# A change to a kernel

A Trainium2 kernel in Tile for eight cores. Each change is traced through the code before it is run; then its result is given, and at the end why.

## The inputs

From the reference program:

~~~python
D_MODEL = 2048
BATCH = 1
SEQ = 256
DEPTH = 2
N_HEADS = 32
N_KV_GROUPS = 4
HEADS_PER_GROUP = N_HEADS // N_KV_GROUPS
D_K = 96
D_V = 64
CMP_BLOCK = 32
CMP_STRIDE = 16
CMP_HIDDEN = 256
SLC_BLOCK = 64
N_SLC = 16
WINDOW = 512
Q_BLOCK = 128
N_BUCKETS = 32
MAX_DISTANCE = 128
POOL_WINDOWS = (2, 4, 8, 16)
N_POOL_GROUPS = len(POOL_WINDOWS)
POOL_GROUP = D_MODEL // N_POOL_GROUPS
D_FF = -(-8 * D_MODEL // (3 * 256)) * 256
EPS = 1e-6
NEG_INF = -1e30
FORCE_SCORE = 1e9
N_NSA_LAYERS = (DEPTH + 1) // 2
N_POOL_LAYERS = DEPTH // 2
Q_WIDTH = N_HEADS * D_K
K_WIDTH = N_KV_GROUPS * D_K
V_WIDTH = N_KV_GROUPS * D_V
GATE_WIDTH = 3 * N_HEADS
NSA_SPLITS = (Q_WIDTH, K_WIDTH, V_WIDTH, K_WIDTH, V_WIDTH, K_WIDTH, V_WIDTH, GATE_WIDTH)
NSA_PROJ = sum(NSA_SPLITS)
kernel_name = 'nsa_pool_interleaved_hybrid'
_drawn_inputs = setup_float32
def setup_float32(seed: int = 0) -> dict:
    key = jax.random.key(0)
    ks = jax.random.split(key, 24)
    A, P = N_NSA_LAYERS, N_POOL_LAYERS
    return {
        'x': _normal(ks[0], (BATCH, SEQ, D_MODEL), 1.0),
        'norm_mix': 1.0 + _normal(ks[1], (DEPTH, D_MODEL), 0.02),
        'norm_ffn': 1.0 + _normal(ks[2], (DEPTH, D_MODEL), 0.02),
        'norm_final': 1.0 + _normal(ks[3], (D_MODEL,), 0.02),
        'rel_bias': _normal(ks[4], (N_BUCKETS, N_HEADS), 0.2),
        'nsa_w_in': _normal(ks[5], (A, D_MODEL, NSA_PROJ), D_MODEL ** -0.5),
        'nsa_pos_k': _normal(ks[6], (A, CMP_BLOCK, D_K), 0.1),
        'nsa_pos_v': _normal(ks[7], (A, CMP_BLOCK, D_V), 0.1),
        'nsa_ck_w1': _normal(ks[8], (A, CMP_BLOCK * D_K, CMP_HIDDEN), (CMP_BLOCK * D_K) ** -0.5),
        'nsa_ck_b1': _normal(ks[9], (A, CMP_HIDDEN), 0.01),
        'nsa_ck_w2': _normal(ks[10], (A, CMP_HIDDEN, D_K), CMP_HIDDEN ** -0.5),
        'nsa_cv_w1': _normal(ks[11], (A, CMP_BLOCK * D_V, CMP_HIDDEN), (CMP_BLOCK * D_V) ** -0.5),
        'nsa_cv_b1': _normal(ks[12], (A, CMP_HIDDEN), 0.01),
        'nsa_cv_w2': _normal(ks[13], (A, CMP_HIDDEN, D_V), CMP_HIDDEN ** -0.5),
        'nsa_w_out': _normal(ks[14], (A, N_HEADS * D_V, D_MODEL), (N_HEADS * D_V) ** -0.5),
        'pool_w_in': _normal(ks[15], (P, D_MODEL, D_MODEL), D_MODEL ** -0.5),
        'pool_w_grp': _normal(ks[16], (P, N_POOL_GROUPS, POOL_GROUP, POOL_GROUP), POOL_GROUP ** -0.5),
        'pool_scale': 1.0 + _normal(ks[17], (P, D_MODEL), 0.1),
        'pool_w_out': _normal(ks[18], (P, D_MODEL, D_MODEL), D_MODEL ** -0.5),
        'ffn_w_gu': _normal(ks[19], (DEPTH, D_MODEL, 2 * D_FF), D_MODEL ** -0.5),
        'ffn_w_down': _normal(ks[20], (DEPTH, D_FF, D_MODEL), D_FF ** -0.5),
    }
def setup_float32(seed=0):
    import zlib
    import numpy as np
    out = dict(_drawn_inputs(seed))
    spreads = {}
    factors = {'norm_mix': 3.778,
     'norm_ffn': 2.997,
     'norm_final': 8.66,
     'nsa_pos_k': 8.0,
     'nsa_ck_b1': 25.108,
     'nsa_cv_b1': 32.206,
     'nsa_pos_v': 3.08}
    for name, (base, spread) in spreads.items():
        noise = np.random.default_rng([zlib.crc32(name.encode()), seed]).standard_normal(out[name].shape)
        drawn = base * np.exp(spread * noise) if base else spread * noise
        out[name] = __import__('jax').numpy.asarray(drawn.astype(out[name].dtype))
    for name, factor in factors.items():
        out[name] = (out[name] * factor).astype(out[name].dtype)
    return out
def setup_inputs():
    return {k: jnp.asarray(v).astype(jnp.bfloat16) for k, v in setup_float32(0).items()}
~~~

## The kernel

This version passes the check below.

~~~python
import math
import numpy as np
import ml_dtypes
from concourse import mybir
import concourse.bass as bass
BF = mybir.dt.bfloat16
F32 = mybir.dt.float32
FH = mybir.dt.float16
I32 = mybir.dt.int32
AF = mybir.ActivationFunctionType
OP = mybir.AluOpType
AX = mybir.AxisListType
G8 = [list(range(8))]
EPS = 1e-6
NEG = -1e30
DFF = 5632
FC = 704
def input_shard_spec():
    return {
        "nsa_w_out": (None, ("core_a", "core_b", "hbm"), None),
        "pool_w_in": (None, None, ("core_a", "core_b", "hbm")),
        "ffn_w_down": (None, ("core_a", "core_b", "hbm"), None),
    }
def _bucket(dist):
    n = np.maximum(dist, 0)
    nf = np.maximum(n, 1).astype(np.float32)
    large = 16 + (np.log(nf / np.float32(16)) / np.float32(math.log(8.0)) * np.float32(16)).astype(np.int32)
    large = np.minimum(large, 31)
    return np.where(n < 16, n, large)
def _bf(a):
    return np.ascontiguousarray(a.astype(ml_dtypes.bfloat16))
def _tables():
    d = 255 - np.arange(511)
    e = np.zeros((33, 511), np.float32)
    b = _bucket(d)
    for j in range(511):
        e[32 if d[j] < 0 else b[j], j] = 1.0
    tm = np.zeros((4, 3, 128, 128), np.float32)
    for gi, w in enumerate((2, 4, 8, 16)):
        full = np.zeros((256, 256), np.float32)
        for t in range(256):
            lo = max(t + 1 - w, 0)
            full[lo:t + 1, t] = 1.0 / (t + 1 - lo)
            full[t, t] -= 1.0
        tm[gi, 0] = full[:128, :128]
        tm[gi, 1] = full[128:, 128:]
        tm[gi, 2] = full[:128, 128:]
    rm = np.zeros((8, 128), np.float32)
    for r in range(8):
        rm[r, 16 * r:16 * r + 16] = 1.0
    cm = (np.arange(128) >= 31).astype(np.float32)
    return _bf(e), _bf(tm), rm, cm
def kernel(tc, ins, outs):
    nc = tc.nc
    out = outs[0]
    e_np, tm_np, rm_np, cm_np = _tables()
    e_d = nc.inline_tensor(e_np, "etab")
    id_d = nc.inline_tensor(_bf(np.eye(128, dtype=np.float32)), "identt")
    tm_d = nc.inline_tensor(tm_np, "tmat")
    aid_d = nc.inline_tensor(_bf(np.eye(128, dtype=np.float32)[::-1]), "antident")
    rm_d = nc.inline_tensor(rm_np, "rmask")
    cm_d = nc.inline_tensor(cm_np.reshape(128, 1), "cmask")
    sp = nc.sync.partition_id()
    ap_ = nc.scalar.partition_id()
    gp = nc.gpsimd.partition_id()
    wq = []
    DEP = mybir.DependencyInfo(mybir.DependencyClass.Sync, mybir.DependencyReason.DATA)
    gate = [None]
    win_ = [5]
    def wdma(o, i, gated=False):
        d = nc.sync.dma_start(out=o, in_=i)
        if gated:
            tc.add_manual_dep(d.ins, gate[0].ins.name, DEP, reason="dma after exchange")
        win = win_[0]
        if len(wq) >= win:
            tc.add_manual_dep(d.ins, wq[-win].ins.name, DEP, reason="dma window")
        wq.append(d)
        return d
    w_in = ins["nsa_w_in"][0].rearrange("(k p) c -> p k c", p=128)
    x = ins["x"][0]
    from contextlib import ExitStack
    with ExitStack() as st:
        cst = st.enter_context(tc.sbuf_pool(name="cst", bufs=1))
        act = st.enter_context(tc.sbuf_pool(name="act", bufs=1))
        wts = st.enter_context(tc.sbuf_pool(name="wts", bufs=1))
        tmp = st.enter_context(tc.sbuf_pool(name="tmp", bufs=2))
        ps = st.enter_context(tc.psum_pool(name="ps", bufs=4))
        ps2 = st.enter_context(tc.psum_pool(name="ps2", bufs=2))
        def acc(shape=(128, 512), dt=F32):
            return ps.tile(list(shape), dt, name="acc", tag="acc")
        def mmt(shape=(128, 512), dt=F32):
            return ps2.tile(list(shape), dt, name="mmt", tag="mm")
        def tpt(shape=(128, 512), dt=F32):
            return ps2.tile(list(shape), dt, name="tpt", tag="tp")
        xr = [[None, None], [None, None]]
        for h in range(2):
            for p in range(2):
                xr[h][p] = act.tile([128, 1024], BF, name=f"xr{h}{p}", tag=f"xr{h}{p}", bufs=2)
        for h in range(2):
            for p in range(2):
                wdma(xr[h][p][:], x[h * 128:(h + 1) * 128, p * 1024:(p + 1) * 1024])
        ident = cst.tile([128, 128], BF, name="ident")
        vecs = cst.tile([128, 128], BF, name="vecs")
        posv = cst.tile([32, 64], BF, name="posv")
        et = cst.tile([33, 511], BF, name="et")
        anti = cst.tile([128, 128], BF, name="anti")
        tbl = cst.tile([33, 4], BF, name="tbl")
        rmask = cst.tile([128, 1], F32, name="rmask_t")
        cmask = cst.tile([128, 1], F32, name="cmask_t")
        idh = cst.tile([128, 128], FH, name="idh")
        idf = cst.tile([128, 128], F32, name="idf")
        ones = cst.tile([128, 128], F32, name="ones")
        warm = cst.tile([128, 1], F32, name="warm")
        nc.vector.memset(warm[:], 1.0)
        nc.scalar.activation(warm[:], warm[:], AF.Square)
        nc.vector.memset(vecs[:], 0.0)
        nc.vector.memset(tbl[:], NEG)
        nc.scalar.dma_start(out=ident[:], in_=id_d[:, :])
        nc.scalar.dma_start(out=et[:], in_=e_d[:, :])
        nc.gpsimd.dma_start(out=tbl[0:32, :], in_=ins["rel_bias"][:, bass.ds(gp * 4, 4)])
        nc.gpsimd.dma_start(out=vecs[0:32, :], in_=ins["norm_mix"].rearrange("l (c p) -> (l c) p", p=128))
        nc.gpsimd.dma_start(out=anti[:], in_=aid_d[:, :])
        nc.gpsimd.memset(ones[:], 1.0)
        nc.vector.tensor_copy(idh[:], ident[:])
        nc.gpsimd.tensor_copy(idf[:], ident[:])
        nc.gpsimd.dma_start(out=vecs[32:64, :], in_=ins["norm_ffn"].rearrange("l (c p) -> (l c) p", p=128))
        nc.gpsimd.dma_start(out=vecs[64:68, :], in_=ins["pool_scale"][0].rearrange("(c p) -> c p", p=128)[bass.ds((gp // 2) * 4, 4), :])
        nc.gpsimd.dma_start(out=vecs[68:70, :], in_=ins["nsa_ck_b1"][0].rearrange("(c p) -> c p", p=128))
        nc.gpsimd.dma_start(out=vecs[70:72, :], in_=ins["nsa_cv_b1"][0].rearrange("(c p) -> c p", p=128))
        nc.gpsimd.dma_start(out=vecs[72:104, 0:96], in_=ins["nsa_pos_k"][0])
        nc.gpsimd.dma_start(out=posv[:], in_=ins["nsa_pos_v"][0])
        nc.gpsimd.dma_start(out=rmask[:], in_=rm_d[:, :].rearrange("r p -> p r")[:, bass.ds(gp, 1)])
        nc.gpsimd.dma_start(out=cmask[:], in_=cm_d[:, :])
        nst = ExitStack()
        nsw = nst.enter_context(tc.sbuf_pool(name="nsw", bufs=1))
        wqt = nsw.tile([128, 16, 384], BF, name="wqt")
        wkt = nsw.tile([128, 3, 16, 96], BF, name="wkt")
        wvg = nsw.tile([128, 16, 76], BF, name="wvg")
        wvw = nsw.tile([128, 16, 64], BF, name="wvw")
        wg96 = nsw.tile([128, 16, 3, 32], BF, name="wg96")
        wvc = nsw.tile([128, 16, 64], BF, name="wvc")
        ck1 = nsw.tile([96, 32, 256], BF, name="ck1")
        cv1 = nsw.tile([64, 32, 256], BF, name="cv1")
        ck2 = nsw.tile([128, 2, 96], BF, name="ck2")
        cv2 = nsw.tile([128, 2, 64], BF, name="cv2")
        wo = nsw.tile([128, 2, 2048], BF, name="wo")
        grp = sp // 2
        for i in range(4):
            wdma(wqt[:, i * 4:(i + 1) * 4, :], w_in[:, i * 4:(i + 1) * 4, bass.ds(sp * 384, 384)])
        def kload(j, off):
            for i in range(2):
                wdma(wkt[:, j, i * 8:(i + 1) * 8, :], w_in[:, i * 8:(i + 1) * 8, bass.ds(grp * 96 + off, 96)])
        def vload(dst, off):
            for i in range(2):
                wdma(dst[:, i * 8:(i + 1) * 8, :], w_in[:, i * 8:(i + 1) * 8, bass.ds(grp * 64 + off, 64)])
        kload(0, 3712)
        wdma(wg96[:].rearrange("p k a b -> p k (a b)"), w_in[:, :, 4992:5088])
        vload(wvg[:, :, 0:64], 4096)
        kload(2, 3072)
        vload(wvc[:], 3456)
        c1 = ins["nsa_ck_w1"][0].rearrange("(l d) f -> d l f", d=96)
        for i in range(4):
            wdma(ck1[:, i * 8:(i + 1) * 8, :], c1[:, i * 8:(i + 1) * 8, :])
        kload(1, 4352)
        vload(wvw[:], 4736)
        c1 = ins["nsa_cv_w1"][0].rearrange("(l d) f -> d l f", d=64)
        for i in range(4):
            wdma(cv1[:, i * 8:(i + 1) * 8, :], c1[:, i * 8:(i + 1) * 8, :])
        wdma(ck2[:], ins["nsa_ck_w2"][0].rearrange("(k p) c -> p k c", p=128))
        wdma(cv2[:], ins["nsa_cv_w2"][0].rearrange("(k p) c -> p k c", p=128))
        for i in range(2):
            wdma(wo[:, i, :], ins["nsa_w_out"][0][i * 128:(i + 1) * 128, :])
        def load_gu(pool, l):
            t = pool.tile([128, 16, 2 * FC], BF, name=f"gu{l}")
            src = ins["ffn_w_gu"][l].rearrange("(k p) c -> p k c", p=128)
            for k in range(0, 16, 4):
                for o in range(2):
                    wdma(t[:, k:k + 4, o * FC:o * FC + 256], src[:, k:k + 4, bass.ds(sp * FC + o * DFF, 256)])
            win_[0] = 3
            for k in range(0, 16, 2):
                for o in range(2):
                    wdma(t[:, k:k + 2, o * FC + 256:(o + 1) * FC], src[:, k:k + 2, bass.ds(sp * FC + o * DFF + 256, FC - 256)])
            return t
        def load_dn(l, gated):
            ts = []
            for k in range(5):
                t = late.tile([128, 2048], BF, name="dn", tag="dn", bufs=9)
                for c in range(2):
                    cs = slice(c * 1024, (c + 1) * 1024)
                    wdma(t[:, cs], ins["ffn_w_down"][l][k * 128:(k + 1) * 128, cs], gated=gated and k + c == 0)
                ts.append(t)
            t = late.tile([128, 2, 512], BF, name="dnt", tag="dnt", bufs=2)
            tail = ins["ffn_w_down"][l][640:704, :].rearrange("p (a b c) -> b p a c", a=2, b=2)
            for b in range(2):
                wdma(t[b * 64:(b + 1) * 64, :, :], tail[b])
            ts.append(t)
            return ts
        gu0 = load_gu(wts, 0)
        def sumsq(xp, full=False):
            ss = tmp.tile([128, 6], F32, name="ss", tag="ss", bufs=4)
            for p in range(2):
                jk = tmp.tile([128, 1024], BF, name="jk", tag="jk", bufs=2)
                if full:
                    nc.scalar.activation(jk[:], xp[p][:], AF.Square, scale=2048.0 ** -0.5, accum_out=ss[:, p:p + 1])
                    continue
                nc.scalar.activation(jk[:, 0:512], xp[p][:, 0:512], AF.Square, scale=2048.0 ** -0.5, accum_out=ss[:, 2 * p:2 * p + 1])
                nc.vector.scalar_tensor_tensor(jk[:, 512:1024], xp[p][:, 512:1024], 1.0 / 2048, xp[p][:, 512:1024], OP.mult, OP.mult, accum_out=ss[:, 2 * p + 1:2 * p + 2])
                if p == 0:
                    nc.vector.tensor_scalar(ss[:, 4:5], ss[:, 0:1], ss[:, 1:2], EPS, OP.add, OP.add)
                else:
                    nc.vector.tensor_scalar(ss[:, 5:6], ss[:, 2:3], ss[:, 3:4], ss[:, 4:5], OP.add, OP.add)
            if full:
                nc.vector.tensor_scalar(ss[:, 5:6], ss[:, 0:1], ss[:, 1:2], EPS, OP.add, OP.add)
            return ss[:, 5:6]
        def newton(v0):
            r = tmp.tile([128, 1], F32, name="rs", tag="rs", bufs=6)
            v = tmp.tile([128, 2], F32, name="rv", tag="rv", bufs=4)
            nc.vector.tensor_scalar(r[:].bitcast(I32), v0.bitcast(I32), -0.5, 1597463007.0, OP.mult, OP.add)
            nc.vector.tensor_scalar(v[:, 1:2], v0, -0.5, None, OP.mult)
            for _ in range(2):
                nc.vector.tensor_scalar(v[:, 0:1], r[:], r[:], v[:, 1:2], OP.mult, OP.mult)
                nc.vector.tensor_scalar(r[:], v[:, 0:1], 1.5, r[:], OP.add, OP.mult)
            return r
        def rstd_of(xp):
            return newton(sumsq(xp))
        def xscale(xp, r):
            xs = nsa.tile([128, 2, 1024], FH, name="xs", tag="xs", bufs=1)
            for p in range(2):
                nc.vector.tensor_scalar(xs[:, p, :], xp[p][:], r[:], None, OP.mult)
            return [xs[:, 0, :], xs[:, 1, :]]
        def xpose(src, idn, gcol, dt, name):
            hT = act.tile([128, 16, 128], dt, name=name, tag="hT", bufs=2)
            last = None
            for c0, n, dve in ((0, 5, True), (5, 3, False), (8, 5, True), (13, 3, False)):
                t = tpt((128, n, 128), dt) if c0 < 8 else acc((128, n, 128), dt)
                for c in range(n):
                    cc = c0 + c
                    nc.tensor.transpose(t[:, c, :], src[cc // 8][:, cc % 8 * 128:(cc % 8 + 1) * 128], idn[:])
                if dve:
                    gb = vT[:, gcol + c0:gcol + c0 + n].unsqueeze(2).to_broadcast([128, n, 128])
                    nc.vector.tensor_tensor(hT[:, c0:c0 + n, :], t[:], gb, OP.mult)
                else:
                    for c in range(n):
                        cc = c0 + c
                        last = nc.scalar.activation(hT[:, cc, :], t[:, c, :], AF.Copy, scale=vT[:, gcol + cc:gcol + cc + 1])
            gate[0] = last
            return hT
        def exchange(h, parts):
            shs = [act.tile([16, 1024], BF, name=f"sh{p}", tag=f"sh{p}", bufs=1) for p in range(2)]
            xns = [act.tile([128, 1024], BF, name=f"xr{h}{p}", tag=f"xr{h}{p}", bufs=2) for p in range(2)]
            with tc.collective(replica_groups=G8, shared_outs=[t[:] for t in shs + xns], sems=6, stream=f"s{h}") as cc:
                incs = []
                for p in range(2):
                    sig = cc.remote_sem_update_broadcast(cc.sems[p], release_for_reading=[parts[p][:]])
                    cc.wait_inc(cc.sems[p], sig.ins.remote_sem_inc(), block_collective=True)
                    incs.append(cc.remote_dma_broadcast_einops(shs[p][:], parts[p][:], remote_sem=cc.sems[2 + p], reduce="R (S p) f -> S p f", op=OP.add, sizes={"S": 8}))
                for p in range(2):
                    incs.append(cc.remote_dma_broadcast_einops(xns[p][:], shs[p][:], remote_sem=cc.sems[4 + p], repeat="R p f -> S (R p) f"))
                for p in range(2):
                    cc.wait_inc(cc.sems[2 + p], incs[p], acquire_for_writing=[parts[p][:]])
                for p in range(2):
                    cc.wait_inc(cc.sems[4 + p], incs[2 + p], acquire=[xns[p][:]])
            return xns
        def rowpar(h, pairs, tail=None, r=None):
            new = []
            if r is not None:
                xm = tmp.tile([128, 2, 1024], BF, name="xm", tag="xm", bufs=1)
                for p in range(2):
                    nc.vector.tensor_scalar(xm[:, p, :], xr[h][p][:], rmask[:], None, OP.mult)
            nk = len(pairs)
            for p in range(2):
                accs = [acc() for _ in range(2)]
                order = [(k, n) for k in range(nk - 1) for n in range(2)] + [(nk - 1, n) for n in range(2)]
                for k, n in order:
                    l, w = pairs[k]
                    c0 = (2 * p + n) * 512
                    nc.tensor.matmul(accs[n][:], lhsT=l, rhs=w[:, c0:c0 + 512], start=(k == 0), stop=(k == nk - 1 and tail is None))
                if tail is not None:
                    tl, tw = tail
                    for n in range(2):
                        nc.tensor.matmul(accs[n][:], lhsT=tl[n * 64:(n + 1) * 64, :], rhs=tw[n * 64:(n + 1) * 64, p, :], start=False, stop=True)
                part = act.tile([128, 1024], BF, name=f"pt{p}", tag=f"pt{p}", bufs=1)
                for n in range(2):
                    sl = slice(n * 512, (n + 1) * 512)
                    if r is None:
                        nc.vector.scalar_tensor_tensor(part[:, sl], xr[h][p][:, sl], rmask[:], accs[n][:], OP.mult, OP.add)
                    else:
                        nc.vector.scalar_tensor_tensor(part[:, sl], accs[n][:], r[:], xm[:, p, sl], OP.mult, OP.add)
                new.append(part)
            xr[h] = exchange(h, new)
        nsa = nst.enter_context(tc.sbuf_pool(name="nsa", bufs=1))
        vT = cst.tile([128, 128], F32, name="vT")
        pvT = cst.tile([64, 32], F32, name="pvT")
        BT = nsa.tile([128, 4, 384], BF, name="BT")
        Pc = nsa.tile([128, 2, 4, 32], FH, name="Pc")
        qT = nsa.tile([96, 4, 256], FH, name="qT")
        kT = nsa.tile([96, 2, 256], FH, name="kT")
        kc = nsa.tile([96, 32], FH, name="kc")
        vbd = nsa.tile([128, 4, 64], FH, name="vbd")
        for t in (Pc, kc, vbd):
            nc.gpsimd.memset(t[:], 0.0)
        SC = 96 ** -0.5
        hTs = [None, None]
        chid = nsa.tile([128, 2, 2, 15], FH, name="chid")
        vvs = [[None, None], [None, None]]
        gat = nsa.tile([128, 2, 12], F32, name="gat")
        E = mybir.EngineType
        def bias_table():
            t = tpt((4, 511))
            nc.tensor.matmul(t[:], lhsT=tbl[:], rhs=et[:], start=True, stop=True)
            gs = nsa.tile([4, 512], BF, name="gs")
            nc.scalar.copy(gs[:, 0:511], t[:])
            gd = tc.dram_tile([4, 512], BF, name="gd")
            nc.gpsimd.dma_start(out=gd[:, 0:511], in_=gs[:, 0:511])
            g = gd[:, :]
            nc.gpsimd.dma_start(out=BT[:], in_=bass.AP(g.tensor, g.offset, [[1, 128], [512, 4], [1, 384]]))
        qa = []
        def qproj(h):
            if h == 0:
                qa.extend(acc((96, 2, 2, 128)) for _ in range(2))
            for k in range(16):
                for hh in range(4):
                    nc.tensor.matmul(qa[hh // 2][:, hh % 2, h, :], lhsT=wqt[:, k, hh * 96:(hh + 1) * 96], rhs=hTs[h][:, k, :],
                                     start=(k == 0 and hh % 2 == 0 and h == 0), stop=(k == 15 and hh % 2 == 1 and h == 1))
            if h == 1:
                nc.scalar.activation(qT[:, 0:2, :], qa[0][:].rearrange("p a h t -> p a (h t)"), AF.Copy, scale=SC)
                nc.vector.tensor_scalar(qT[:, 2:4, :], qa[1][:].rearrange("p a h t -> p a (h t)"), SC, None, OP.mult)
        def tproj(w, m):
            a = mmt((m, 2, 128))
            for h in range(2):
                for k in range(16):
                    nc.tensor.matmul(a[:, h, :], lhsT=w(k), rhs=hTs[h][:, k, :], start=(k == 0), stop=(k == 15))
            return a
        kA = nsa.tile([96, 16, 16], FH, name="kA")
        kB = nsa.tile([96, 16, 16], FH, name="kB")
        vA = nsa.tile([64, 16, 16], FH, name="vA")
        vB = nsa.tile([64, 16, 16], FH, name="vB")
        def addpos(a, A_, B_, m, pt, o):
            av = a[:].rearrange("p h (n l) -> p (h n) l", l=16)
            for dst, oo in ((A_, o), (B_, o + 16)):
                nc.vector.tensor_tensor(dst[:], av, pt[0:m, oo:oo + 16].unsqueeze(1).to_broadcast([m, 16, 16]), OP.add)
        def hidden(w1, A_, B_):
            ch = acc((128, 2, 16))
            for m in range(2):
                for l in range(32):
                    rhs = A_[:, 0:15, l] if l < 16 else B_[:, 1:16, l - 16]
                    nc.tensor.matmul(ch[:, m, 0:15], lhsT=w1[:, l, m * 128:(m + 1) * 128], rhs=rhs, start=(l == 0), stop=(l == 31))
            return ch
        def gelu(ch, kv):
            cx = nsa.tile([128, 2, 15], F32, name="cx", tag="cx", bufs=2)
            cy = nsa.tile([128, 2, 15], F32, name="cy", tag="cy", bufs=2)
            nc.vector.tensor_tensor(cx[:], ch[:, :, 0:15], vT[:, 68 + 2 * kv:70 + 2 * kv].unsqueeze(2).to_broadcast([128, 2, 15]), OP.add)
            yield
            nc.vector.tensor_tensor(cy[:], cx[:], cx[:], OP.mult)
            yield
            nc.vector.scalar_tensor_tensor(cy[:], cy[:], 1.0 / 0.044715, cx[:], OP.add, OP.mult)
            nc.scalar.activation(cy[:], cy[:], AF.Tanh, scale=0.044715 * math.sqrt(2.0 / math.pi))
            yield
            nc.vector.scalar_tensor_tensor(chid[:, kv, :, :], cy[:], 1.0, cx[:], OP.add, OP.mult)
        def vproj(w, n, h, br):
            a = mmt((128, 76))
            for k in range(16):
                nc.tensor.matmul(a[:, 0:n], lhsT=hTs[h][:, k, :], rhs=w[:, k, :], start=(k == 0), stop=(k == 15))
            v = nsa.tile([128, 64], FH, name=f"v{br}{h}")
            nc.vector.tensor_copy(v[:], a[:, 0:64])
            vvs[br][h] = v
            if n > 64:
                nc.scalar.activation(gat[:, h, :], a[:, 64:76], AF.Tanh, scale=0.5)
                nc.vector.tensor_scalar(gat[:, h, :], gat[:, h, :], 0.5, 0.5, OP.mult, OP.add)
                if h == 0:
                    nc.vector.tensor_scalar(gat[:, 0, 0:4], gat[:, 0, 0:4], cmask[:], None, OP.mult)
        def s_mm(h, br):
            nb = h + 1
            nk = nb * 128
            hpb = 4 // nb
            ss = []
            for i in range(nb):
                s = acc((128, hpb, nk))
                nc.tensor.matmul(s[:], lhsT=anti[:], rhs=BT[:, i * hpb:(i + 1) * hpb, 256 - nk:256], start=True, stop=False)
                for j in range(hpb):
                    nc.tensor.matmul(s[:, j, :], lhsT=qT[:, i * hpb + j, h * 128:(h + 1) * 128], rhs=kT[:, br, 0:nk], start=False, stop=(j == hpb - 1))
                ss.append(s)
            return ss
        def gate_w(sm, h, c):
            w = nsa.tile([128, 4], F32, name="w", tag="w", bufs=6)
            nc.vector.reciprocal(w[:], sm[:])
            nc.vector.tensor_tensor(w[:], w[:], gat[:, h, c * 4:(c + 1) * 4], OP.mult)
            return w
        def s_exp(h, br, ss):
            nb = h + 1
            nk = nb * 128
            hpb = 4 // nb
            P = nsa.tile([128, 4, nk], FH, name="P", tag=f"P{h}", bufs=2)
            sm = nsa.tile([128, 4], F32, name="sm", tag="sm", bufs=6)
            nm = tmp.tile([128, 4], F32, name="nm", tag="nm", bufs=4)
            for i, s in enumerate(ss):
                nc.vector.tensor_reduce(nm[:, i * hpb:(i + 1) * hpb], s[:], AX.X, OP.max, negate=True)
                for j in range(hpb):
                    hh = i * hpb + j
                    nc.scalar.activation(P[:, hh, :], s[:, j, :], AF.Exp, bias=nm[:, hh:hh + 1], accum_out=sm[:, hh:hh + 1])
            return P, sm
        def s_gate(h, br, P, sm, act_eng=False):
            w = gate_w(sm, h, br + 1)
            if act_eng:
                for hh in range(4):
                    nc.scalar.activation(P[:, hh, :], P[:, hh, :], AF.Copy, scale=w[:, hh:hh + 1])
                return
            if h == 0:
                nc.vector.tensor_tensor(P[:], P[:], w[:].unsqueeze(2).to_broadcast([128, 4, 128]), OP.mult)
                return
            for hh in range(4):
                nc.vector.tensor_scalar(P[:, hh, :], P[:, hh, :], w[:, hh:hh + 1], None, OP.mult)
        def s_trans(h, br, P):
            PTs = []
            for b in range(h + 1):
                t = tpt((128, 4, 128), FH)
                for hh in range(4):
                    nc.tensor.transpose(t[:, hh, :], P[:, hh, b * 128:(b + 1) * 128], idh[:])
                PT = nsa.tile([128, 4, 128], FH, name="PT", tag="PT", bufs=6)
                if (b + h + br) % 2 == 0:
                    nc.vector.tensor_copy(PT[:], t[:])
                else:
                    nc.scalar.copy(PT[:], t[:])
                PTs.append(PT)
            return PTs
        def c_mm():
            s = mmt((128, 2, 4, 32))
            for h in range(2):
                o = 31 + 128 * (1 - h)
                nc.tensor.matmul(s[:, h, :, 0:15], lhsT=anti[:], rhs=BT[:, :, o:o + 225:16], start=(h == 0), stop=False)
                for hh in range(4):
                    nc.tensor.matmul(s[:, h, hh, 0:15], lhsT=qT[:, hh, h * 128:(h + 1) * 128], rhs=kc[:, 0:15], start=False, stop=(h == 1 and hh == 3))
            return s
        def c_exp(s):
            nm = tmp.tile([128, 2, 4], F32, name="cnm", tag="cnm", bufs=1)
            sx = nsa.tile([128, 2, 4, 15], F32, name="sx")
            nc.vector.tensor_reduce(nm[:], s[:, :, :, 0:15], AX.X, OP.max)
            nc.vector.tensor_tensor(sx[:], s[:, :, :, 0:15], nm[:].unsqueeze(3).to_broadcast([128, 2, 4, 15]), OP.subtract)
            nc.scalar.activation(Pc[:, :, :, 0:15], sx[:], AF.Exp)
        def c_gate():
            sm = nsa.tile([128, 2, 4], F32, name="csm")
            nc.vector.tensor_reduce(sm[:], Pc[:, :, :, 0:15], AX.X, OP.add)
            yield
            nc.vector.reciprocal(sm[:], sm[:])
            yield
            nc.vector.tensor_tensor(sm[:], sm[:], gat[:, :, 0:4], OP.mult)
            yield
            nc.vector.tensor_tensor(Pc[:], Pc[:], sm[:].unsqueeze(3).to_broadcast([128, 2, 4, 32]), OP.mult)
        def c_trans():
            t = tpt((128, 2, 128), FH)
            for h in range(2):
                nc.tensor.transpose(t[:, h, :], Pc[:, h, :, :].rearrange("p a b -> p (a b)"), idh[:])
            PcT = nsa.tile([128, 2, 128], FH, name="PcT")
            nc.scalar.copy(PcT[:], t[:])
            return PcT
        def run(*gs):
            gs = list(gs)
            while gs:
                for g in list(gs):
                    if next(g, gs) is gs:
                        gs.remove(g)
        def combine_a(h, PTs):
            o = mmt((128, 2, 128))
            for i in range(2):
                seq = [(b, br) for br in range(2) for b in range(h + 1)]
                for n, (b, br) in enumerate(seq):
                    for e in range(2):
                        nc.tensor.matmul(o[64 * e:64 * e + 64, i, :], lhsT=vvs[br][b][:], rhs=PTs[br][b][:, 2 * i + e, :],
                                         start=(i == 0 and n == 0), stop=False)
            return o
        def combine_b(h, o, PcT):
            for i in range(2):
                for e in range(2):
                    nc.tensor.matmul(o[64 * e:64 * e + 64, i, :], lhsT=vbd[:, 2 * i + e, :], rhs=PcT[:, h, :], start=False, stop=(i == 1))
            oT = nsa.tile([128, 2, 128], FH, name="oT", tag="oT", bufs=2)
            nc.vector.tensor_copy(oT[:], o[:])
            return oT
        def out_proj(h, oT):
            rowpar(h, [(oT[:, i, :], wo[:, i, :]) for i in range(2)])
        def keep(t, n):
            for _ in range(n):
                nc.tensor.matmul(t[:], lhsT=wz[:, 0:128], rhs=wz[:], start=True, stop=True)
        st.enter_context(tc.manual_schedule(engines={E.Pool}))
        with tc.manual_schedule(engines={E.PE, E.DVE, E.Activation}):
            wz = nsa.tile([128, 512], BF, name="wz")
            nc.vector.memset(wz[:], 0.0)
            t0 = mmt((128, 512))
            keep(t0, 9)
            v0 = sumsq(xr[0])
            t1 = tpt((128, 32), BF)
            nc.tensor.transpose(t1[:], vecs[0:32, :], ident[0:32, 0:32])
            keep(t0, 6)
            r0 = newton(v0)
            nc.vector.tensor_copy(vT[:, 0:32], t1[:])
            xs0 = xscale(xr[0], r0)
            v1 = sumsq(xr[1], full=True)
            bias_table()
            hTs[0] = xpose(xs0, idh, 0, FH, "hn")
            nc.gpsimd.tensor_copy(wvg[:, :, 64:76].rearrange("p k (a b) -> p k a b", a=3), wg96[:, :, :, bass.ds(gp * 4, 4)])
            r1 = newton(v1)
            xs1 = xscale(xr[1], r1)
            qproj(0)
            hTs[1] = xpose(xs1, idh, 0, FH, "hn")
            qproj(1)
            a = tproj(lambda k: wkt[:, 0, k, :], 96)
            nc.scalar.copy(kT[:, 0, :], a[:].rearrange("p h t -> p (h t)"))
            t0 = tpt((128, 96), BF)
            nc.tensor.transpose(t0[:, 0:32], vecs[32:64, :], ident[32:64, 32:64])
            nc.tensor.transpose(t0[:, 32:96], vecs[64:128, :], ident[64:128, 64:128])
            nc.vector.tensor_copy(vT[:, 32:128], t0[:])
            t0 = tpt((64, 32), BF)
            nc.tensor.transpose(t0[:], posv[:], ident[0:32, 0:32])
            nc.vector.tensor_copy(pvT[:], t0[:])
            vproj(wvg, 76, 0, 0)
            s00 = s_mm(0, 0)
            vproj(wvg, 76, 1, 0)
            P00 = s_exp(0, 0, s00)
            s10 = s_mm(1, 0)
            P10 = s_exp(1, 0, s10)
            a = tproj(lambda k: wkt[:, 2, k, :], 96)
            addpos(a, kA, kB, 96, vT, 72)
            a = tproj(lambda k: wvc[:, k, :], 64)
            s_gate(0, 0, *P00)
            s_gate(1, 0, *P10)
            addpos(a, vA, vB, 64, pvT, 0)
            PT00 = s_trans(0, 0, P00[0])
            chk = hidden(ck1, kA, kB)
            run(gelu(chk, 0))
            PT10 = s_trans(1, 0, P10[0])
            a = tproj(lambda k: wkt[:, 1, k, :], 96)
            nc.scalar.copy(kT[:, 1, :], a[:].rearrange("p h t -> p (h t)"))
            a = mmt((96, 16))
            for m in range(2):
                nc.tensor.matmul(a[:, 0:15], lhsT=ck2[:, m, :], rhs=chid[:, 0, m, :], start=(m == 0), stop=(m == 1))
            nc.vector.tensor_scalar(kc[:, 0:15], a[:, 0:15], 0.5, None, OP.mult)
            s01 = s_mm(0, 1)
            P01 = s_exp(0, 1, s01)
            s11 = s_mm(1, 1)
            cs = c_mm()
            c_exp(cs)
            P11 = s_exp(1, 1, s11)
            chv = hidden(cv1, vA, vB)
            s_gate(0, 1, *P01)
            run(gelu(chv, 1), c_gate())
            vproj(wvw, 64, 0, 1)
            vproj(wvw, 64, 1, 1)
            keep(tpt(), 1)
            PT01 = s_trans(0, 1, P01[0])
            keep(tpt(), 3)
            a = acc((16, 64))
            for m in range(2):
                nc.tensor.matmul(a[0:15, :], lhsT=chid[:, 1, m, :], rhs=cv2[:, m, :], start=(m == 0), stop=(m == 1))
            for hh in range(4):
                nc.vector.tensor_scalar(vbd[hh * 32:hh * 32 + 15, hh, :], a[0:15, :], 0.5, None, OP.mult)
            PcT = c_trans()
            o0 = combine_a(0, [PT00, PT01])
            oT = combine_b(0, o0, PcT)
            s_gate(1, 1, *P11)
            keep(tpt(), 1)
            out_proj(0, oT)
            PT11 = s_trans(1, 1, P11[0])
            o1 = combine_a(1, [PT10, PT11])
            oT = combine_b(1, o1, PcT)
            out_proj(1, oT)
            keep(tpt(), 6)
        nst.close()
        late = st.enter_context(tc.sbuf_pool(name="late", bufs=1, reuse_waits="tile"))
        def load_late():
            p_in = ins["pool_w_in"][0].rearrange("(k p) c -> p k c", p=128)
            for i in range(4):
                wdma(pin[:, i * 4:(i + 1) * 4, :], p_in[:, i * 4:(i + 1) * 4, :])
            pg = ins["pool_w_grp"][0].rearrange("g c d -> (g c) d")
            for i in range(2):
                wdma(pgr[:, i, :], pg[bass.ds(sp * 256 + i * 128, 128), :])
            wdma(tmt[:], tm_d[:, :, :, :].rearrange("g a s t -> s g a t")[:, bass.ds(grp, 1), :, :].rearrange("s g a t -> s (g a) t"))
            for i in range(4):
                for c in range(2):
                    cs = slice(c * 1024, (c + 1) * 1024)
                    wdma(pwo[i][:, cs], ins["pool_w_out"][0][bass.ds(grp * 512 + i * 128, 128), cs])
            return load_gu(late, 1)
        pin = late.tile([128, 16, 256], BF, name="pin")
        pgr = late.tile([128, 2, 512], BF, name="pgr")
        tmt = late.tile([128, 3, 128], BF, name="tmt")
        gf = late.tile([128, 2048], BF, name="gf")
        def ffn_pre(h, gcol):
            r = rstd_of(xr[h])
            hT = xpose([xr[h][0], xr[h][1]], ident, gcol, BF, "hT")
            dg = tmp.tile([128, 128], F32, name="dg", tag="dg", bufs=1)
            nc.vector.tensor_scalar(dg[:], idf[:], r[:], None, OP.mult)
            rp = tpt((128, 128))
            nc.tensor.matmul(rp[:], lhsT=ones[:], rhs=dg[:], start=True, stop=True)
            rB = tmp.tile([128, 128], F32, name="rB", tag="rB", bufs=2)
            nc.scalar.copy(rB[:], rp[:])
            return r, hT, rB
        def ffn_gu(h, pre, gu):
            r, hT, rB = pre
            hid = act.tile([128, 6, 128], BF, name="hid", tag="hid", bufs=2)
            for j in range(3):
                pb = mmt((128, 4, 128))
                if j < 2:
                    tl = [256 * j, 256 * j + 128, FC + 256 * j, FC + 256 * j + 128]
                else:
                    tl = [512, FC + 512]
                for i, w in enumerate(tl):
                    for k in range(16):
                        nc.tensor.matmul(pb[:, i, :], lhsT=gu[:, k, w:w + 128], rhs=hT[:, k, :], start=(k == 0), stop=(k == 15))
                sg = tmp.tile([128, 2, 128], F32, name="sg", tag="sg", bufs=2)
                if j < 2:
                    nc.vector.tensor_tensor(sg[:], pb[:, 0:2, :], rB[:].unsqueeze(1).to_broadcast([128, 2, 128]), OP.mult)
                    nc.scalar.activation(sg[:], sg[:], AF.Silu)
                    nc.vector.tensor_tensor(hid[:, 2 * j:2 * j + 2, :], pb[:, 2:4, :], sg[:], OP.mult)
                else:
                    for k in range(16):
                        for e in range(2):
                            w = e * FC + 640
                            nc.tensor.matmul(pb[64 * e:64 * e + 64, 2, :], lhsT=gu[:, k, w:w + 64], rhs=hT[:, k, :], start=(k == 0), stop=(k == 15))
                    nc.vector.tensor_tensor(sg[:, 0, :], pb[:, 0, :], rB[:], OP.mult)
                    nc.scalar.activation(sg[:, 0, :], sg[:, 0, :], AF.Silu)
                    nc.vector.tensor_tensor(hid[:, 4, :], pb[:, 1, :], sg[:, 0, :], OP.mult)
                    up = tmp.tile([64, 128], F32, name="up", tag="up", bufs=2)
                    nc.vector.tensor_tensor(sg[0:64, 1, :], pb[0:64, 2, :], rB[0:64, :], OP.mult)
                    nc.scalar.activation(sg[0:64, 1, :], sg[0:64, 1, :], AF.Silu)
                    nc.vector.tensor_copy(up[:], pb[64:128, 2, :])
                    nc.vector.tensor_tensor(hid[0:64, 5, :], sg[0:64, 1, :], up[:], OP.mult)
                    nc.vector.tensor_copy(hid[64:128, 5, :], hid[0:64, 5, :])
            return hid
        def ffn_dn(h, pre, hid, dn):
            rowpar(h, [(hid[:, k, :], dn[k]) for k in range(5)], tail=(hid[:, 5, :], dn[5]), r=pre[0])
        def pool_pre(h):
            return rstd_of(xr[h]), xpose([xr[h][0], xr[h][1]], ident, 16, BF, "hT")
        ub = []
        def pool_front(h, pre):
            r, hT = pre
            a = mmt((128, 256))
            for k in range(16):
                nc.tensor.matmul(a[:], lhsT=hT[:, k, :], rhs=pin[:, k, :], start=(k == 0), stop=(k == 15))
            u = late.tile([128, 256], FH, name=f"u{h}")
            nc.vector.tensor_scalar(u[:], a[:], r[:], None, OP.mult)
            ub.append(u)
            a = mmt((128, 2, 128))
            for c in range(2):
                cs = slice(c * 128, (c + 1) * 128)
                if h == 0:
                    nc.tensor.matmul(a[:, c, :], lhsT=ub[0][:, cs], rhs=tmt[:, 0, :], start=True, stop=True)
                else:
                    nc.tensor.matmul(a[:, c, :], lhsT=ub[0][:, cs], rhs=tmt[:, 2, :], start=True, stop=False)
                    nc.tensor.matmul(a[:, c, :], lhsT=ub[1][:, cs], rhs=tmt[:, 1, :], start=False, stop=True)
            pT = late.tile([128, 2, 128], FH, name="pT", tag="pT", bufs=2)
            nc.scalar.copy(pT[:], a[:])
            a = mmt((128, 4, 128))
            for d in range(4):
                for c in range(2):
                    nc.tensor.matmul(a[:, d, :], lhsT=pgr[:, c, d * 128:(d + 1) * 128], rhs=pT[:, c, :], start=(c == 0), stop=(c == 1))
            mT = late.tile([128, 4, 128], FH, name="mT", tag="mT", bufs=2)
            nc.vector.tensor_tensor(mT[:], a[:], vT[:, 64:68].unsqueeze(2).to_broadcast([128, 4, 128]), OP.mult)
            return mT
        def pool_out(h, mT):
            rowpar(h, [(mT[:, d, :], pwo[d]) for d in range(4)])
        pr0 = ffn_pre(0, 32)
        dn0 = load_dn(0, True)
        pwo = [late.tile([128, 2048], BF, name="pwo", tag="dn", bufs=9) for _ in range(4)]
        gu1 = load_late()
        hd0 = ffn_gu(0, pr0, gu0)
        pr1 = ffn_pre(1, 32)
        ffn_dn(0, pr0, hd0, dn0)
        hd1 = ffn_gu(1, pr1, gu0)
        pp = pool_pre(0)
        ffn_dn(1, pr1, hd1, dn0)
        pool_out(0, pool_front(0, pp))
        mT1 = pool_front(1, pool_pre(1))
        pr0 = ffn_pre(0, 48)
        dn1 = load_dn(1, True)
        wdma(gf[:], ins["norm_final"][:].unsqueeze(0).to_broadcast([128, 2048]))
        pool_out(1, mT1)
        hd0 = ffn_gu(0, pr0, gu1)
        pr1 = ffn_pre(1, 48)
        ffn_dn(0, pr0, hd0, dn1)
        hd1 = ffn_gu(1, pr1, gu1)
        ffn_dn(1, pr1, hd1, dn1)
        for h in range(2):
            ys = []
            xgs = []
            for p in range(2):
                xg = late.tile([128, 1024], F32, name="xg", tag="xg", bufs=1) if p == 0 else tmp.tile([128, 1024], F32, name="xg", tag="xm", bufs=1)
                xgs.append(xg)
            nc.vector.tensor_tensor(xgs[0][:], xr[h][0][:], gf[:, 0:1024], OP.mult)
            v0 = sumsq(xr[h], full=True)
            nc.vector.tensor_tensor(xgs[1][:], xr[h][1][:], gf[:, 1024:2048], OP.mult)
            r = newton(v0)
            for p in range(2):
                y = late.tile([128, 1024], BF, name="y", tag="y", bufs=2)
                ys.append(y)
            nc.scalar.activation(ys[1][:, 0:768], xgs[1][:, 0:768], AF.Copy, scale=r[:])
            nc.vector.tensor_scalar(ys[0][:], xgs[0][:], r[:], None, OP.mult)
            nc.sync.dma_start(out=out[0, h * 128:(h + 1) * 128, 0:1024], in_=ys[0][:])
            nc.vector.tensor_scalar(ys[1][:, 768:1024], xgs[1][:, 768:1024], r[:], None, OP.mult)
            nc.scalar.dma_start(out=out[0, h * 128:(h + 1) * 128, 1024:2048], in_=ys[1][:])
~~~

## The check

Each version is built for the chip and then run in the instruction-level simulator with its race detector on. The run must end, and the outputs must be finite and agree with the reference within bounds. A version can fail by a data race, a semaphore race, a deadlock, NaN or inf, wrong values, a read of memory that it has not written, or a refusal by the build. The simulator fills memory that was never written with NaN and refuses most reads of bytes that still belong to an earlier tile. Tile gives a tile its slot at its first write; tiles of one tag take their slots in the order in which the code first writes them, while other ready work may be reordered; a deadlock over slots is found when the kernel is built. The race detector takes semaphore waits and drains, with what follows from them, as order. Queue order serves between TensorE's matmuls and transposes, except in the row-tile case below; on another engine it does not order a compute instruction's write after an earlier compute instruction's read, whatever the distance. It also counts as data races, when nothing orders them, two engines on one PSUM bank and 32-partition quadrant, reads included; two matmuls from different row tiles of one tiling mode into one bank and quadrant; and two Pool instructions in which different Q7 cores both read or both write the same 16 partitions, the cores being counted from each operand's start partition. A wait on an engine's compute instruction covers its earlier compute instructions. Most reads of SBUF or PSUM bytes last written under another tensor's name are refused, padding included.

## Change 1, to the kernel above

~~~diff
--- before.py
+++ after.py
@@ -221,8 +221,12 @@
                 nc.vector.tensor_scalar(v[:, 0:1], r[:], r[:], v[:, 1:2], OP.mult, OP.mult)
                 nc.vector.tensor_scalar(r[:], v[:, 0:1], 1.5, r[:], OP.add, OP.mult)
             return r
+        def rsqrt(v0):
+            r = tmp.tile([128, 1], F32, name="rs", tag="rs", bufs=6)
+            nc.gpsimd.tensor_scalar(r[:], v0, -0.5, None, OP.pow)
+            return r
         def rstd_of(xp):
-            return newton(sumsq(xp))
+            return rsqrt(sumsq(xp))
         def xscale(xp, r):
             xs = nsa.tile([128, 2, 1024], FH, name="xs", tag="xs", bufs=1)
             for p in range(2):
@@ -686,7 +690,7 @@
             nc.vector.tensor_tensor(xgs[0][:], xr[h][0][:], gf[:, 0:1024], OP.mult)
             v0 = sumsq(xr[h], full=True)
             nc.vector.tensor_tensor(xgs[1][:], xr[h][1][:], gf[:, 1024:2048], OP.mult)
-            r = newton(v0)
+            r = rsqrt(v0)
             for p in range(2):
                 y = late.tile([128, 1024], BF, name="y", tag="y", bufs=2)
                 ys.append(y)
~~~

### Trace

1. Hunks in order. Hunk 1 adds `rsqrt(v0)`: one `nc.gpsimd.tensor_scalar(r[:], v0, -0.5, None, OP.pow)` into a [128, 1] F32 tile, tag "rs", bufs 6. It also makes `rstd_of` call it, which touches `ffn_pre` (4 calls) and `pool_pre` (2 calls). Hunk 2 swaps `newton(v0)` for `rsqrt(v0)` in the output loop (2 calls). No PSUM bank or hand-written semaphore is touched; tag "rv" loses users.

2. Operand legality. Input `ss[:, 5:6]` is F32 in SBUF, [128, 1], start partition 0, byte offset 20, a multiple of 4. Output `r` is [128, 1] F32 in SBUF. The Trainium skill says GpSimd cannot touch PSUM, and neither operand lies there. The form `(out, in, scalar, None, op)` is the one used on VectorE at `nc.vector.tensor_scalar(v[:, 1:2], v0, -0.5, None, OP.mult)`. The Trainium skill does not say whether Pool implements `pow`; that stays a residual build risk, with no printed line against it.

3. Values. With `full=False`, column 4 is ss0 + ss1 + EPS and column 5 is ss2 + ss3 + column 4. Each term carries 1/2048, since the Square scale 2048^-0.5 is squared, so column 5 is mean(x²) + 1e-6. With `full=True`, column 5 is ss0 + ss1 + EPS. Both are positive, so power -0.5 gives a finite 1/sqrt. `newton` approximated the same quantity by the 1597463007 seed and two refinements, so the result differs only by its small error.

4. Who writes `v0` before Pool reads it? In both forms a VectorE `tensor_scalar` writes `ss[:, 5:6]`, on the same tile object that is passed on. The read-after-write now crosses engines, DVE to Pool, and Tile puts a semaphore on tracked tile accesses. Unwritten columns of `ss` (2 to 4 in the full form) are outside the slice read.

5. Who reads `r`? Readers are `dg` in `ffn_pre`, `u` in `pool_front`, `part` in `rowpar` with `r=pre[0]`, and in the output loop `ys[0]`, a tail slice of `ys[1]` and an ACT copy with `scale=r[:]`. All take `r[:]` of the Pool-written tile, under that name. Tile's semaphores cover Pool to DVE and Pool to ACT.

6. Slots of "rs". First writes in code order: newton r0 (slot 0) and r1 (1), then FFN 0 halves 0 and 1 (2, 3), pool halves (4, 5), FFN 1 halves (reuse 0, 1), output halves (2, 3). Reuse of 0 waits for `xscale`, long done. Reuse of 2 at the first output half waits for `ffn_dn(0, pr0, ...)` of layer 0, which precedes it. For `ss` (bufs 4) the fifth tile waits for the first one's reader, and no reader sits behind a later `ss` write.

7. Can the Pool queue deadlock? `st.enter_context(tc.manual_schedule(engines={E.Pool}))` keeps Pool in code order. If the exchanges' waits and sends sit on Pool too (the expansion is not printed), the order is: exchange 0, exchange 1 of `out_proj`; rsqrt 0, rsqrt 1; exchange 0, then the pool layer's rsqrt 0; exchange 1. The tightest spots are `pr1 = ffn_pre(1, 32)` before `ffn_dn(0, ...)`, and `pr0 = ffn_pre(0, 48)` before `pool_out(1, mT1)`. The first needs attention's exchange 1, already issued. The second needs `pool_out(0, ...)`'s exchange, also earlier, and no result of `pool_out(1)`. Every core runs the same order, so nothing waits on a later Pool entry. Added delay is possible; a cycle is not.

8. Pool neighbours and Q7 cores. The other Pool compute operations are memsets, the `idf` copy and the `wvg` copy, all starting at partition 0, as does `rsqrt`. Core k serves partitions 16k to 16k+15 in each, so no 16 partitions change core. No Pool instruction reads an `rs` tile. When Pool overwrites a reused slot, its previous writer and readers are on DVE, or a Pool write by the same core; the tile release waits on the accessors.

9. Removed block. The `newton` steps in these paths take their own `rv` accesses away. `gate[0]` comes from the last ACT copy in `xpose`, and the DMA window is untouched.

10. Weighing. No certain fault emerged. The riskiest new access is Pool's read of `ss[:, 5:6]` just written by DVE, closed by Tile's cross-engine dependency on that tile. Pool order is consistent with the data flow. The open point is acceptance of `pow` on Pool. The forecast is a pass.

Verdict before the run: it passes the check (chance of passing: 80 in 100).

### Result

The version was refused by the build.

~~~text
AssertionError: tensor_scalar on nc.gpsimd: op0=pow and op1=bypass must each be one of bypass, add, subtract, mult, max, min, is_equal, is_gt, is_ge, is_le, is_lt, the Pool engine's TENSOR_SCALAR op set (neuron-cc: NCC_IXCG966 "Instruction engine check failed (Pool)"; a bit-vector op pair is a Vector-engine-only form there, NCC_IBIR766). not_equal and the bit-vector ops run on nc.vector.tensor_scalar; divide, pow, mod and abs_max on neither engine's tensor_scalar
~~~

## Trying a fix

Step 2 left Pool's acceptance of `pow` open; the message closes it. `op0=pow` is outside Pool's listed TENSOR_SCALAR set, while `op1=bypass` is inside it. The line is `nc.gpsimd.tensor_scalar(r[:], v0, -0.5, None, OP.pow)` in `rsqrt`, reached first through `rstd_of` in `ffn_pre`. The output loop calls the same helper, so one mend serves both places, and no other printed line uses `pow`. Moving the line to VectorE does not help, since the message excludes `pow` there too. A repair can form v^-0.5 from listed ops and keep the work on Pool. The two refinements of `newton` use only `mult` and `add`. The seed works on int32 bit patterns, so it stays on VectorE, in the form that already passes.

~~~diff
--- before.py
+++ after.py
@@ -224,5 +224,10 @@
         def rsqrt(v0):
             r = tmp.tile([128, 1], F32, name="rs", tag="rs", bufs=6)
-            nc.gpsimd.tensor_scalar(r[:], v0, -0.5, None, OP.pow)
+            v = tmp.tile([128, 2], F32, name="rv", tag="rv", bufs=4)
+            nc.vector.tensor_scalar(r[:].bitcast(I32), v0.bitcast(I32), -0.5, 1597463007.0, OP.mult, OP.add)
+            nc.gpsimd.tensor_scalar(v[:, 1:2], v0, -0.5, None, OP.mult)
+            for _ in range(2):
+                nc.gpsimd.tensor_scalar(v[:, 0:1], r[:], r[:], v[:, 1:2], OP.mult, OP.mult)
+                nc.gpsimd.tensor_scalar(r[:], v[:, 0:1], 1.5, r[:], OP.add, OP.mult)
             return r
         def rstd_of(xp):
~~~

All five Pool instructions use `mult` and `add`, both in the printed set, and the arithmetic is that of `newton`, so the values stay within bounds. All operands are fp32 in SBUF from partition 0, one Q7 core per 16 partitions. The slots of "rs" and "rv" rotate as in the passing kernel, and Pool's order still follows the data. The remaining risk is a refusal of [128, 1] pointer scalars on Pool; it weighs little. Chance of passing: 85 in 100.

The patched version passed the check.

The run confirms that the build accepts the `mult` and `add` forms on Pool, [128, 1] scalars included, and that the check passes; nothing was run on a chip. The patch takes out the refused `pow` and puts the arithmetic of `newton` in its place. It gives up the single-instruction root and leaves the seed on VectorE, with a handoff to Pool. A root by ScalarE `AF.Sqrt` with `nc.vector.reciprocal` would take the work off Pool.

## Why change 1 failed

An engine's `tensor_scalar` accepts only the operations in that engine's set for the instruction; the build's message states the rule. Operands, shapes, values and semaphores play no part. Before the change these roots went through `newton`, whose instructions ran on VectorE and used nothing beyond multiplication and addition.

On a chip. The build refuses this version, so no program exists and nothing reaches a chip.

The trace in hindsight. The false step is the forecast of step 10, and step 2 led to it. Step 2 checked memory, dtype and partition, then leaned on the argument form, which VectorE uses in `nc.vector.tensor_scalar(v[:, 1:2], v0, -0.5, None, OP.mult)`. That line shows `mult` on another engine and nothing about `pow` on Pool. Step 2 named `pow` on Pool as a residual risk, yet the verdict was a pass at 80 in 100.

The printed kernel gave a hint: its only Pool compute calls are `memset` and `tensor_copy`, every reciprocal root of the norms goes through `newton`, and `OP.pow` occurs nowhere.

Step 7 rests on an expansion of the exchanges that is not printed. The failing version never ran, but the patched version also computes these roots on Pool, and it ended without a deadlock. Step 8's remark that no Pool instruction reads an `rs` tile holds for the change as traced; in the patched version the refinements read it on Pool, and the check passed.

Step 3 gives the squared scale as the reason for every 1/2048, which holds only for the Square activations; the VectorE terms carry `1.0 / 2048` directly, so its value is right. None of these bears on the refusal.

To carry over. When a change moves arithmetic to another engine or brings in a new ALU operation, check that operation against that engine's set for that instruction; a call of the same form with another operation on another engine does not show that this one is accepted.
